# A change to a kernel

A Trainium2 kernel in raw Bass. Each change is traced through the code before it is run; then its result is given, and at the end why.

## The inputs

From the reference program:

~~~python
D_MODEL = 1024
BATCH = 1
SEQ = 1024
DEPTH = 2
DEC_BATCH = 8
DEC_SEQ = 1
PAST_LEN = 2048
PAGE_SIZE = 128
HEAD_DIM = 64
MIX_WIDTH = D_MODEL
N_HEADS = MIX_WIDTH // HEAD_DIM
H_A = N_HEADS // 2
H_B = N_HEADS - H_A
W_A = H_A * HEAD_DIM
W_B = H_B * HEAD_DIM
DILATED_PATTERNS = ((128, 1), (512, 4), (2048, 16))
WIN_MAX = max(w for w, _ in DILATED_PATTERNS)
BAND_BLOCK = 128
ROPE_THETA = 500000.0
ROT_DIM = HEAD_DIM // 4
MLSTM_CHUNK = 128
D_FF = 11 * D_MODEL // 4
CONV_W = 3
PLE_DIM = 256
RMS_EPS = 1e-6
NEG_INF = -1e30
IN_SPLITS = (W_A, 2 * W_A, 3 * W_A, 3 * W_A + W_B, 3 * W_A + 2 * W_B, 3 * W_A + 3 * W_B, 3 * W_A + 4 * W_B)
IN_COLS = 3 * W_A + 4 * W_B + 2 * H_B
kernel_name = 'dilated_mlstm_hybrid_step'
_drawn_inputs = setup_inputs
def setup_inputs(seed: int = 0) -> dict:
    key = jax.random.key(seed)
    ks = jax.random.split(key, 28)
    f32 = jnp.float32
    nrm = lambda k, shape, scale: jax.random.normal(k, shape, f32) * scale
    gain = lambda k, shape: 1.0 + 0.05 * jax.random.normal(k, shape, f32)
    w_buf = min(WIN_MAX, PAST_LEN)
    b_gates = jnp.concatenate([nrm(ks[10], (DEPTH, H_B), 0.1),
                               3.0 + 2.0 * jax.random.uniform(ks[11], (DEPTH, H_B), f32)], axis=-1)
    return {
        'x_prompt': nrm(ks[0], (BATCH, SEQ, D_MODEL), 1.0),
        'x_sample': nrm(ks[1], (DEC_BATCH, DEC_SEQ, D_MODEL), 1.0),
        'cache_win_k': nrm(ks[2], (DEPTH, DEC_BATCH, w_buf, H_A, HEAD_DIM), 1.0),
        'cache_win_v': nrm(ks[3], (DEPTH, DEC_BATCH, w_buf, H_A, HEAD_DIM), 1.0),
        'state_C': nrm(ks[4], (DEPTH, DEC_BATCH, H_B, HEAD_DIM, HEAD_DIM), 0.1),
        'state_n': nrm(ks[5], (DEPTH, DEC_BATCH, H_B, HEAD_DIM), 0.5),
        'state_m': nrm(ks[6], (DEPTH, DEC_BATCH, H_B), 0.5),
        'state_conv': nrm(ks[7], (DEPTH, DEC_BATCH, CONV_W - 1, D_FF), 1.0),
        'p_prompt': nrm(ks[8], (DEPTH, BATCH, SEQ, PLE_DIM), 1.0),
        'p_sample': nrm(ks[9], (DEPTH, DEC_BATCH, DEC_SEQ, PLE_DIM), 1.0),
        'norm_mix': gain(ks[12], (DEPTH, D_MODEL)),
        'w_in': nrm(ks[13], (DEPTH, D_MODEL, IN_COLS), D_MODEL ** -0.5),
        'q_norm': gain(ks[14], (DEPTH, HEAD_DIM)),
        'k_norm': gain(ks[15], (DEPTH, HEAD_DIM)),
        'b_gates': b_gates,
        'out_norm_a': gain(ks[16], (DEPTH, W_A)),
        'out_norm_b': gain(ks[17], (DEPTH, W_B)),
        'w_out': nrm(ks[18], (DEPTH, MIX_WIDTH, D_MODEL), MIX_WIDTH ** -0.5),
        'norm_ffn': gain(ks[19], (DEPTH, D_MODEL)),
        'w_up': nrm(ks[20], (DEPTH, D_MODEL, 2 * D_FF), D_MODEL ** -0.5),
        'conv_w': nrm(ks[21], (DEPTH, CONV_W, D_FF), CONV_W ** -0.5),
        'conv_b': nrm(ks[22], (DEPTH, D_FF), 0.02),
        'w_down': nrm(ks[23], (DEPTH, D_FF, D_MODEL), D_FF ** -0.5),
        'norm_ple': gain(ks[24], (DEPTH, D_MODEL)),
        'w_ple_gate': nrm(ks[25], (DEPTH, D_MODEL, D_MODEL), D_MODEL ** -0.5),
        'w_ple_proj': nrm(ks[26], (DEPTH, PLE_DIM, D_MODEL), PLE_DIM ** -0.5),
    }
def setup_inputs(seed=0):
    import zlib
    import numpy as np
    out = dict(_drawn_inputs(seed))
    spreads = {}
    factors = {'conv_b': 3.434, 'norm_ple': 4.709}
    for name, (base, spread) in spreads.items():
        noise = np.random.default_rng([zlib.crc32(name.encode()), seed]).standard_normal(out[name].shape)
        drawn = base * np.exp(spread * noise) if base else spread * noise
        out[name] = __import__('jax').numpy.asarray(drawn.astype(out[name].dtype))
    for name, factor in factors.items():
        out[name] = (out[name] * factor).astype(out[name].dtype)
    return out
~~~

## The kernel

This version passes the check below. Parts that the changes do not touch are left out, as marked.

~~~python
from contextlib import ExitStack
import math
import numpy as np
import concourse.bass as bass
from concourse import mybir
F32 = mybir.dt.float32
F32R = mybir.dt.float32r
I32 = mybir.dt.int32
ALU = mybir.AluOpType
ACT = mybir.ActivationFunctionType
AX = mybir.AxisListType
P = 128
# ... lines 13 to 16 left out
NB = 8
TOK = SEQ + NB
NT = SEQ // P
CH = TOK // 3
PAST = 2048
HD = 64
NH = 8
WA = NH * HD
PAIRS = NH // 2
# ... lines 26 to 29 left out
CW = 3
PLE = 256
EPS = 1e-6
SCALE = HD ** -0.5
# ... lines 34 to 41 left out
NVEC = 2 * NB + CW + 1
# ... lines 43 to 137 left out
ROUND = {3: (0, 0), 4: (0, 1), 5: (1, 0), 7: (1, 1)}
# ... lines 139 to 145 stand in the diff
    w_hi=NBLK, w_split=NBLK * PIECES, gemm_done=GEMM_ALL, vec_in=32, x_spilled=64, x_back0=16, x_back1=16, ygain_in=16, gout_in=32,
    split_hi=72, split_lo=72, sq_ready=72, sq_used=72, ss_ready=7, rstd_done=6, root_first=6, rcol_done=1,
    tile_first=6, tile_summed=6, gz_abs=1, gz_ln=1, lf_done=1, gates_read=9, z_done=72, qk_norm=12, qk_ssq=12, qk_rs=12, turned=40, q_evac=20, k_evac=20,
    s_ready=32, s_masked=64, p_done=64, t0_ready=64, t1_ready=32, pt0=64, pt1=32, o_ready=32, oc_done=32, ob_ready=32, o_read=32,
    o_exp=4, ysq_done=32, yb_done=32, ya_rs=1, ya_done=8, pz_set=1, yb_stored0=64, yb_stored1=112, z_stored0=384, z_stored1=384, gr_ready=1, rows_done=1, iw_done=4, gc_ready=1,
    uc_done=1, em_done=1, mg_stored=48, r_in=48, ib_ready=4, rb_ready=8, rm_done=8, d_done=64,
    yr_sum=2, yr_first=2, a_ready=32, sc_done=32, ws_done=32, n_ready=32, n_read=32, u_ready=32, c_upd=36, ct_ready=4, ct_done=4,
    c_stored=192, zb_in=48, mz_in=208, mo_in=16, kq_used=24, st_ready=1, sp_max=1, sp_exp=1, pj_ready=1, pj_back=1, pj_done=1,
    k_in0=192, k_in1=192, v_in0=96, v_in1=96, v_in2=96, v_in3=96, q_in0=64, q_in1=64, v_used=24, so_done=1,
    sc_exp_in=1, sc_exp=1, sa_done=1, sa_stored=16, mem_done=1, mh_stored=32, cst_in=16, cs_out=16, cst_out=32,
    ys_in=48, yt_ready=9, yn_done=9, yh_done=18, yl_done=18, yst_in0=32, yst_in1=32, yst_in2=32, yst_in3=32, wo_done=24,
    gate_read=66, conv_1=66, gelu_done=66, y_val=66, y_hi=66, y_lo=66, dn_read=264, p_in=32, pt_ready=9,
# ... lines 158 to 163 left out
def since(l):
    def at(sem, v):
        return sem, l * PER[sem.name] - FIRST.get(sem.name, 0) + v
    return at
class Steps:
    def __init__(self, eng, step):
        self.eng, self.step, self.n = eng, step, {}
    def __call__(self, ins, sem=None, wait=True):
        sem = self.step if sem is None else sem
        key = sem.name
        self.n[key] = self.n.get(key, 0) + 1
# ... lines 175 to 177 left out
def build(nc, A, O):
    with ExitStack() as ctx:
# ... lines 180 to 183 left out
        def shared(name, shape, before, stack=ctx):
# ... lines 185 to 188 left out
        lo, lof = shared("lo", [P, KT, TOK], "vectors")
# ... lines 190 to 192 left out
        ident = sb("ident", [P, P])
# ... lines 194 to 214 left out
        kvb = sb("kvb", [P, 4, WA], F32, mid)
# ... lines 216 to 240 left out
        mh = sb("mh", [P, 2, HD // 2], F32, mid)
# ... lines 242 to 256 left out
        ps = ctx.enter_context(nc.psum_tensor("ps", [P, 8, 512], F32))
# ... lines 258 to 260 left out
        Zd = nc.dram_tensor("z_scratch", [7, NB, WA], F32).ap()
# ... lines 262 to 279 left out
        z_done, qk_norm, qk_ssq, qk_rs, turned, q_evac, k_evac = [sem(n) for n in (
            "z_done", "qk_norm", "qk_ssq", "qk_rs", "turned", "q_evac", "k_evac")]
# ... lines 282 to 293 left out
        a_ready, sc_done, ws_done, n_ready, n_read, u_ready, c_upd, ct_ready, ct_done, c_stored = [sem(n) for n in (
            "a_ready", "sc_done", "ws_done", "n_ready", "n_read", "u_ready", "c_upd", "ct_ready", "ct_done", "c_stored")]
        zb_in, mz_in, mo_in = sem("zb_in"), sem("mz_in"), sem("mo_in")
        kq_used, st_ready, sp_max, sp_exp, pj_ready, pj_back, pj_done = [sem(n) for n in (
            "kq_used", "st_ready", "sp_max", "sp_exp", "pj_ready", "pj_back", "pj_done")]
# ... lines 299 to 313 left out
        ctx.enter_context(nc.allow_non_contiguous_dma(reason="small vectors"))
# ... lines 315 to 354 left out
            return early[32 * l + r:32 * l + r + n, 0:DFF]
# ... lines 356 to 366 stand in the diff
            if s >= 16:
                return lof[:, 4096 + (s - 16) * WA:4096 + (s - 15) * WA].rearrange("p (k n) -> p k n", k=4)
            return hif.rearrange("p (k n) -> p k n", k=KT)[:, 4 * (s % 2):4 * (s % 2) + 4, tok(s // 2)]
        def y_stage(t):
            if t < 2:
                return kvb[:, 2 * t:2 * t + 2, :].rearrange("p a c -> p (a c)")
# ... lines 373 to 377 left out
        def one_hot(h, n, g=0):
            return ident[32 * g:32 * g + NH, 32 * g + h:32 * g + h + 1].to_broadcast([NH, n])
# ... lines 380 to 382 left out
        def _(sp):
# ... lines 384 to 392 left out
            sp.dma_start(ident[:, :], A["c_ident"]).then_inc(ident_in, 16)
# ... lines 394 to 426 left out
            for l in range(DEPTH):
# ... lines 428 to 440 left out
                def store_pair(p):
                    z, h2, first = p % 2, p % PAIRS, 0 if p < PAIRS else 3
                    cols = slice(h2 * P, h2 * P + P)
                    if p < PAIRS:
                        sp.wait_ge(*at(qk_norm, 3 * (p + 1)))
                    sp.wait_ge(*at(z_done, (NT + 1) * (p + 1)))
                    for c in range(2):
                        sp.dma_start(Zd[first + c, :, cols], zt[0:NB, z, NT, c * P:(c + 1) * P]).then_inc(z_stored[z], 16)
                    vv = zt[0:NB, z, NT, VO:OG].rearrange("p (e d) -> p e d", e=2)[:, :, 0:HD]
                    sp.dma_start(Zd[first + 2, :, cols].rearrange("b (e d) -> b e d", e=2), vv).then_inc(z_stored[z], 16)
                    if p < PAIRS:
# ... lines 452 to 454 left out
                        for e in range(2):
                            a = VO + e * (HD + 1)
                            sp.dma_start(vo[:, :, 2 * h2 + e, :], zt[:, z, 0:NT, a:a + HD]).then_inc(z_stored[z], 16)
# ... lines 458 to 460 left out
                        sp.dma_start(vs[:, 2 * h2:2 * h2 + 2, :], vv).then_inc(z_stored[z], 16)
                def store_memory(q):
                    sp.wait_ge(*at(ct_done, q + 1))
                    cp = O["C_p"][l].rearrange("z h v k -> v (z h) k")
                    sp.dma_start(cp[:, 2 * q:2 * q + 2, :], cT[:, :].rearrange("v (h k) -> v h k", h=2)).then_inc(c_stored, 16)
                    npv = O["n_p"][l].rearrange("z h k -> (z h k)").rearrange("(q a) -> q a", a=1)
                    for e in range(2):
                        a = e * (HD + 1) + HD
                        sp.dma_start(npv[q * P + e * HD:q * P + (e + 1) * HD, :], Cst2[e * HD:(e + 1) * HD, q % 2, a:a + 1]).then_inc(c_stored, 16)
                def load_keys(i):
                    b, r = divmod(i, 3)
                    if i >= 2:
                        sp.wait_ge(*at(kq_used, i - 1))
                    if r == 0:
                        sp.dma_start(kvb[:, 2 + b % 2, :], Zd[0, b:b + 1, :].to_broadcast([P, WA])).then_inc(q_in[b % 2], 16)
                    sp.dma_start(kvb[:, i % 2, :], cached("cache_win_k", b, r)).then_inc(k_in[i % 2], 16)
# ... lines 477 to 483 left out
                def load_strips(t):
                    sp.wait_ge(*at(gemm_done, GEMM_IN + (NT + 1) * (2 * PAIRS - 1) + t + 1))
                    load_values(2 * t)
                    load_values(2 * t + 1)
# ... lines 488 to 509 left out
                for p in range(PAIRS, 2 * PAIRS - 1):
                    h2 = p % PAIRS
                    if p == PAIRS:
                        for z in range(2):
                            sp.wait_ge(*at(z_stored[z], stored_value(PAIRS - 2 + z)))
                        load_keys(0)
                        load_keys(1)
                        sp.wait_ge(*at(rows_done, 1))
                        for g in range(1, 4):
                            sp.dma_start(rowr[32 * g:32 * g + NH, :], rowr[0:NH, :]).then_inc(r_in, 16)
                        sp.dma_start(Gd[0], gz[0:NB, NT, 0:NH]).then_inc(mg_stored, 16)
# ... lines 521 to 531 stand in the diff
                            for j in range(2):
                                sp.dma_start(mg[x:P:2, j:j + 1], Gd[j].rearrange("b h -> (b h)").rearrange("(q a) -> q a", a=1)).then_inc(mz_in, 16)
                            sp.dma_start(mg[x:P:2, 2:3], A["state_m"][l].rearrange("b h -> (b h)").rearrange("(q a) -> q a", a=1)).then_inc(mz_in, 16)
                            sp.dma_start(mn[x:P:2, :], A["state_n"][l].rearrange("b h k -> (b h) k")).then_inc(mz_in, 16)
# ... lines 536 to 538 left out
                    sp.wait_ge(*at(o_exp, h2 + 1))
                    sp.dma_start(Zd[6, :, h2 * P:h2 * P + P], zt[0:NB, p % 2, NT, OG:ZW]).then_inc(z_stored[p % 2], 16)
                    sp.wait_ge(*at(yb_done, NT * (h2 + 1)))
                    yv = Yd[0:SEQ, p * P:p * P + P].rearrange("(t p) c -> p t c", p=P)
                    sp.dma_start(yv, yb[:, :, :]).then_inc(yb_stored[1], 16)
                    store_memory(h2)
                last = 2 * PAIRS - 1
# ... lines 546 to 553 stand in the diff
                sp.dma_start(mz[:, 2 * HD:2 * HD + 32], Zd[5].rearrange("b (r d) -> (b r) d", d=32)).then_inc(mz_in, 16)
                sp.dma_start(lof[:, 0:2048], A["state_C"][l].rearrange("b h (x v) k -> (b h x) (v k)", x=2)).then_inc(cst_in, 16)
# ... lines 556 to 558 left out
                sp.wait_ge(*at(rb_ready, 2 * PAIRS))
# ... lines 560 to 565 stand in the diff
                sp.dma_start(Zd[6, :, WA - P:WA], zt[0:NB, last % 2, NT, OG:ZW]).then_inc(z_stored[last % 2], 16)
                sp.wait_ge(*at(z_stored[1], stored_value(last)))
                sp.dma_start(mz[:, 2 * HD + 32:3 * HD], Zd[6].rearrange("b (r d) -> (b r) d", d=32)).then_inc(mo_in, 16)
# ... lines 569 to 573 left out
                sp.dma_start(O["C_s"][l].rearrange("b h (x v) k -> (b h x) (v k)", x=2), lof[:, 0:2048]).then_inc(cs_out, 16)
# ... lines 575 to 579 left out
                sp.dma_start(Hd.rearrange("b (r d) -> (b r) d", d=32), mh[:, 0, :]).then_inc(mh_stored, 16)
                sp.dma_start(Sd[1].rearrange("b (r d) -> (b r) d", d=32), mh[:, 1, :]).then_inc(mh_stored, 16)
# ... lines 582 to 638 left out
            sp.wait_ge(c_stored, DEPTH * PER["c_stored"])
# ... lines 640 to 688 left out
        def _(pe):
# ... lines 690 to 733 left out
            for t in range(5):
                turn_x(t)
                if t == 1:
                    n = DEPTH * 3 * KT
                    pe.wait_ge(gst_in, 16 * 3 * DEPTH)
                    nc.tensor.transpose(ps[:, 6, 0:n], gst_rows(0, n), ident[0:n, 0:n]).then_inc(vectors_turned, 1)
            pe.wait_ge(const_set, 7)
            pe.wait_ge(vectors_set, 1)
            for l in range(DEPTH):
                at = since(l)
                B = l * NBLK
                def products(p, first, last):
                    width = in_width(p)
                    for n in range(first, last):
                        t, k = divmod(n, KT)
                        i = p * (NT + 1) + t
                        if k == 0 and p:
                            if 1 <= p <= PAIRS and t == 1:
                                pe.wait_ge(*at(pt1, far(NU * (p - 1))))
                            else:
                                pe.wait_ge(*at(z_done, z_before(p, t)))
                        elif k == 0 and t >= 5:
                            pe.wait_ge(*at(z_done, t - 4 if t == 5 else t - 3))
# ... lines 757 to 786 left out
                def turn_qk(p):
                    pe.wait_ge(*at(z_done, (NT + 1) * p + NT))
# ... lines 789 to 835 left out
                def turn_back(p, qb):
                    pe.wait_ge(*at(oc_done, NT * p + qb + 1))
                    nc.tensor.transpose(ps[:, 6, P:2 * P], oa[:, :], ident[:, :]).then_inc(ob_ready, 1)
                pe.wait_ge(*at(tl_done, 0))
                for t in range(NT):
# ... lines 841 to 844 left out
                    elif l == 0 and t == 3:
                        turn_vectors()
                    elif t == 1:
# ... lines 848 to 850 left out
                pe.wait_ge(*at(z_done, 6))
# ... lines 852 to 856 left out
                pe.wait_ge(*at(z_done, NT))
                scores(0, 0)
                pe.wait_ge(*at(k_evac, 1))
                for p in range(PAIRS):
                    for u in range(NU):
# ... lines 862 to 864 left out
                        elif e and p + 1 < PAIRS:
# ... lines 866 to 897 left out
                def gate_rows():
                    for j in range(4):
                        for x in range(4):
                            t = 4 * (j % 2) + x
                            mm = nc.tensor.transpose(ps[0:NH, j, x * P:(x + 1) * P],
                                                     gz[:, t, (j // 2) * NH:(j // 2 + 1) * NH], ident[:, :])
                    mm.then_inc(gr_ready, 1)
                def gate_columns():
                    pe.wait_ge(*at(rows_done, 1))
                    for c in range(NT):
                        nc.tensor.transpose(ps[:, 4, c * NH:(c + 1) * NH], att[0:NH, c * P:(c + 1) * P],
                                            ident[0:NH, 0:NH])
                        mm = nc.tensor.transpose(ps[:, 4, 64 + c * NH:64 + (c + 1) * NH],
                                                 att[0:NH, 3 * SEQ + c * P:3 * SEQ + (c + 1) * P], ident[0:NH, 0:NH])
# ... lines 912 to 916 left out
                def turn_y(t):
# ... lines 918 to 925 left out
                    for k in range(KT):
                        mm = nc.tensor.transpose(ps[:, y_bank(t) + k // 4, (k % 4) * m:(k % 4 + 1) * m],
                                                 y_stage(t)[0:m, k * P:(k + 1) * P], ident[0:m, 0:m])
                    mm.then_inc(yt_ready, 1)
                for q in range(PAIRS):
# ... lines 931 to 935 left out
                    def kq(c):
# ... lines 937 to 941 left out
                                                  qT[r, c * P:(c + 1) * P], start=True, stop=True)
# ... lines 943 to 955 stand in the diff
                            nc.tensor.matmul(ps[0:HD, 6, :].rearrange("p (k n) -> p k n", k=4), pZ[:, a:a + HD], value_place(i), start=(i == 0), stop=(i == 23)).then_inc(v_used, 1)
# ... lines 957 to 963 left out
                    else:
# ... lines 965 to 975 stand in the diff
                    pe.wait_ge(*at(n_read, NT * q))
# ... lines 977 to 981 left out
                    next_products(done[1], done[2])
# ... lines 983 to 988 stand in the diff
                                                  row_part(2 * e + j, j), start=True, stop=True)
# ... lines 990 to 994 left out
                    for c in range(NT):
# ... lines 996 to 1003 left out
                        mm.then_inc(u_ready, 1)
# ... lines 1005 to 1011 stand in the diff
                        for e in range(2):
# ... lines 1013 to 1020 left out
                                         Cst, start=False, stop=True).then_inc(n_ready, 1)
                        if q + 1 == PAIRS:
# ... lines 1023 to 1028 stand in the diff
                    pe.wait_ge(*at(c_upd, 9 * (q + 1)))
                    for e in range(2):
                        mm = nc.tensor.transpose(ps[0:HD, turned_bank(q), e * P:(e + 1) * P], Cst[:, e * (HD + 1):e * (HD + 1) + HD], ident[:, :])
                    mm.then_inc(ct_ready, 1)
                pe.wait_ge(*at(n_read, NT * PAIRS))
                def turn_embedding(t):
# ... lines 1035 to 1041 left out
                    for k in range(2):
                        mm = nc.tensor.transpose(ps[:, t % 2, k * m:(k + 1) * m], src[:, k * P:(k + 1) * P], ident[0:m, 0:m])
# ... lines 1044 to 1046 left out
                for c in range(3):
# ... lines 1048 to 1050 left out
                    for o in range(KT):
# ... lines 1052 to 1056 left out
                        elif j >= 3:
# ... lines 1058 to 1171 left out
        def _(act):
            do = Steps(act, act_step)
            def scale_block(g, first, last):
# ... lines 1175 to 1177 left out
                for k in range(first, last):
                    w = raw[:, s, k * 256:(k + 1) * 256]
                    do(nc.scalar.activation(w, w, ACT.Identity, scale=gout[:, k:k + 1]), wait=(k + 1 == last))
# ... lines 1181 to 1204 left out
            def high(l, i, c, k):
                n = (3 * l + i) * KT + k
                do(nc.scalar.activation(hi[:, k, col(c)], X[:, k, col(c)], ACT.Identity, scale=gains[:, n:n + 1]), split_hi, wait=False)
# ... lines 1208 to 1226 left out
            for l in range(DEPTH):
                at = since(l)
                B = l * NBLK
                def z_evac(p, t):
# ... lines 1231 to 1244 left out
                    do(nc.scalar.activation(zt[0:m, z, t, 0:2 * P], src[:, 0:2 * P], ACT.Identity, scale=r), wait=False)
                    if p >= PAIRS:
                        do(nc.scalar.activation(zt[0:m, z, t, OG:ZW], src[:, 3 * P:4 * P], ACT.Identity, scale=r), wait=False)
# ... lines 1248 to 1257 left out
                def thin_scale(p):
                    z, r = p % 2, rcol[0:NB, NT:NT + 1]
                    act.wait_ge(*at(tile_summed, THIN.index(p) + 1))
                    if p >= PAIRS:
                        og = zt[0:NB, z, NT, OG:ZW]
                        do(nc.scalar.activation(og, og, ACT.Identity, scale=r), wait=False)
                    qk = zt[0:NB, z, NT, 0:2 * P]
                    do(nc.scalar.activation(qk, qk, ACT.Identity, scale=r), wait=False)
# ... lines 1266 to 1279 left out
                def probabilities(p, u):
# ... lines 1281 to 1284 left out
                    do(nc.scalar.activation(s, s, ACT.Exp, scale=SCALE, bias=nm[:, g % 2:g % 2 + 1],
                                             accum_out=dsum[:, g // 2 % 3, g % 2:g % 2 + 1]), p_done, wait=False)
# ... lines 1287 to 1297 left out
                def head_root(p, x):
# ... lines 1299 to 1301 left out
                    do(nc.scalar.activation(qs36[:, 1, hc], qs36[:, 1, hc], ACT.Exp, scale=-0.5), qk_rs, wait=False)
# ... lines 1303 to 1311 left out
                for t in range(NT + 1):
# ... lines 1313 to 1317 left out
                    elif t == NT - 1:
# ... lines 1319 to 1321 left out
                for p in range(PAIRS):
                    for u in range(NU):
# ... lines 1324 to 1335 left out
                        elif p + 1 < PAIRS:
# ... lines 1337 to 1345 left out
                        if p == 0 and u == 9:
                            act.wait_ge(*at(gz_abs, 1))
                            do(nc.scalar.activation(gt[:, :, :], gt[:, :, :], ACT.Exp, scale=-1.0))
                            do(nc.scalar.activation(gt[:, :, :], gt[:, :, :], ACT.Ln, bias=one1[:, :]), gz_ln)
                def output_gates(p):
                    act.wait_ge(*at(z_done, (NT + 1) * (p + 1)))
                    own = [zt[:, p % 2, 0:NT, OG:ZW], zt[0:NB, p % 2, NT, OG:ZW]]
                    for og in own:
                        do(nc.scalar.activation(og, og, ACT.Exp, scale=-1.0), wait=(og is own[1]))
                    for og in own:
                        do(nc.scalar.activation(og, og, ACT.Ln, bias=one1[0:og.shape[0], :]), wait=(og is own[1]))
                    for og in own:
                        do(nc.scalar.activation(og, og, ACT.Exp, scale=-1.0), o_exp if og is own[1] else None, wait=False)
                def output_squares(q, c):
                    act.wait_ge(*at(n_read, NT * q + c + 1))
                    do(nc.scalar.activation(oa[:, :], yb[:, c, :], ACT.Square, accum_out=ysq[:, q, c:c + 1]), ysq_done)
                def y_root_first(n, first, end):
                    own = slice(NT + 1 + first, NT + 1 + end)
                    act.wait_ge(*at(yr_sum, n))
                    do(nc.scalar.activation(yrs[:, own], ssq[:, own], ACT.Ln, scale=1.0 / WA, bias=eps[:, :]))
                    do(nc.scalar.activation(yrs[:, own], yrs[:, own], ACT.Exp, scale=-0.5), yr_first)
                def y_first(t):
# ... lines 1368 to 1370 left out
                    do(nc.scalar.activation(y, y, ACT.Identity, scale=yrs[:, t:t + 1]), ya_done, wait=False)
                for q in range(PAIRS):
# ... lines 1373 to 1381 left out
                    if q == 0:
# ... lines 1383 to 1385 left out
                        do(nc.scalar.activation(em[:, :, :], ps[:, 4, 64:128].rearrange("p (c h) -> p c h", c=NT), ACT.Exp, scale=-1.0), em_done)
# ... lines 1387 to 1393 left out
                    for c in range(NT):
                        do(nc.scalar.activation(att[:, 2 * SEQ + c * P:2 * SEQ + (c + 1) * P], ps[:, 3 + c // 4, (c % 4) * P:(c % 4 + 1) * P],
                                                ACT.Exp, bias=mpb[:, q, c:c + 1]), iw_done if c == NT - 1 else None, wait=False)
                    next_tiles(done[1], done[2])
                    for c in range(NT):
                        if c % 4 == 0:
                            act.wait_ge(*at(rm_done, 2 * q + c // 4 + 1))
                        for e in range(2):
                            d = att[:, e * SEQ + c * P:e * SEQ + (c + 1) * P]
                            h = 2 * q + e
# ... lines 1404 to 1411 stand in the diff
                        if c == 3 and q + 1 < PAIRS:
                            output_gates(p)
# ... lines 1414 to 1419 stand in the diff
                            scale_block(n + c // 4, 0, KT // 2)
                        elif q == 2 and c in (2, 5):
# ... lines 1422 to 1428 stand in the diff
                            scale_block(n + c // 5, 0, KT)
                        elif q + 1 == PAIRS and c == 4:
                            round_block(n, True)
                        elif q + 1 == PAIRS and c == 6:
# ... lines 1433 to 1436 left out
                        elif q + 1 == PAIRS and c == 7:
# ... lines 1438 to 1459 left out
                for c in range(3):
                    for o in range(KT):
# ... lines 1462 to 1472 left out
                        if c == 1:
                            if o == 0:
                                act.wait_ge(*at(c_stored, 48 * PAIRS))
# ... lines 1476 to 1561 left out
        def _(dve):
# ... lines 1563 to 1595 left out
            def row_square(t):
# ... lines 1597 to 1599 left out
                do(v.tensor_tensor_reduce(out=sums[0:rows(t), :], in0=x, in1=x, scale=1.0, scalar=0.0, op0=ALU.mult, op1=ALU.add,
                                          accum_out=yrs[0:rows(t), t:t + 1]), x_sum_v)
# ... lines 1602 to 1621 left out
            for l in range(DEPTH):
# ... lines 1623 to 1625 left out
                def norm_squares(p, x):
                    w = slice(3 * x, 3 * x + 3)
                    dve.wait_ge(*at(z_done, (NT + 1) * p + 3 * x + 3))
# ... lines 1629 to 1675 left out
                for t in range(NT + 1):
# ... lines 1677 to 1682 left out
                    elif t == NT - 1:
# ... lines 1684 to 1711 left out
                def masked(p, u):
# ... lines 1713 to 1722 left out
                    do(v.tensor_tensor_reduce(out=s, in0=src, in1=mask[:, SEQ - n:SEQ], scale=1.0, scalar=-3e38,
                                              op0=ALU.add, op1=ALU.max, accum_out=mx[:, e:e + 1]))
                    do(v.tensor_scalar(nm[:, g % 2:g % 2 + 1], mx[:, e:e + 1], -SCALE, None, ALU.mult), s_masked, wait=False)
# ... lines 1726 to 1745 left out
                for p in range(PAIRS):
                    for u in range(NU):
                        if u + 1 < NU:
                            masked(p, u + 1)
                        elif p + 1 < PAIRS:
# ... lines 1751 to 1770 left out
                        elif p == 0 and u == 12:
                            dve.wait_ge(*at(gz_ln, 1))
                            do(v.tensor_tensor(out=f, in0=f, in1=gt[:, :, :], op=ALU.subtract), lf_done)
                        elif u == 14:
                            y_squares(p, rowr[:, :], slice(0, 4))
                outputs_copied(PAIRS - 1, NT - 1)
                outputs(PAIRS - 1, NT - 1)
                y_squares(PAIRS - 1, rowr[:, :], slice(4, NT))
                def sample_max():
                    dve.wait_ge(*at(zb_in, 48))
                    do(v.tensor_tensor(out=sv[:, 0, :], in0=zb[:, 0, :], in1=zb[:, 1, :], op=ALU.mult))
# ... lines 1782 to 1788 stand in the diff
                    dve.wait_ge(*at(sp_exp, 1))
                    do(v.reciprocal(small[:, 12:13], small[:, 11:12]))
                    do(v.tensor_scalar(sm, sm, small[:, 12:13], None, ALU.mult), pj_ready)
                    do(v.tensor_scalar(sv[:, 0, :], zb[:, 2, :], sm[:, 384:385], None, ALU.mult))
                def sample_turned():
                    dve.wait_ge(*at(pj_back, 1))
                    dve.wait_ge(*at(pz_set, 1))
                    for r in range(3):
                        src = ps[:, 7, r * HD:(r + 1) * HD].rearrange("p (b h) -> p b h", b=NB)
                        own = lof[:, 5632 + r * WA:5632 + r * WA + NB * (HD + NH)].rearrange("p (b x) -> p b x", b=NB)[:, :, 0:NH]
                        do(v.tensor_copy(own, src), pj_done if r == 2 else None, wait=False)
# ... lines 1800 to 1802 left out
                def memory_gates():
                    dve.wait_ge(*at(mz_in, 208))
                    do(v.tensor_tensor(out=mg[:, 5:6], in0=lf_, in1=m0_, op=ALU.add))
                    do(v.tensor_tensor(out=m1_, in0=mg[:, 5:6], in1=ig_, op=ALU.max))
                    do(v.tensor_tensor(out=mg[:, 7:8], in0=mg[:, 5:6], in1=m1_, op=ALU.subtract))
                    do(v.tensor_tensor(out=mg[:, 8:9], in0=ig_, in1=m1_, op=ALU.subtract))
                    do(v.tensor_scalar(mg[:, 9:10], m1_, -1.0, None, ALU.mult), sc_exp_in)
                    do(v.tensor_scalar(mk, mk, SCALE, None, ALU.mult))
                    do(v.tensor_tensor(out=mt[:, :], in0=mq, in1=mk, op=ALU.mult))
                    do(v.tensor_reduce(out=mg[:, 12:13], in_=mt[:, :], axis=AX.X, op=ALU.add))
                    do(v.tensor_tensor(out=mt[:, :], in0=mq, in1=mn[:, :], op=ALU.mult))
                    do(v.tensor_reduce(out=mg[:, 13:14], in_=mt[:, :], axis=AX.X, op=ALU.add))
                def memory_keys():
                    dve.wait_ge(*at(sc_exp, 1))
                    do(v.tensor_tensor(out=mg[:, 12:13], in0=mg[:, 12:13], in1=ws_, op=ALU.mult))
                    do(v.scalar_tensor_tensor(out=mg[:, 13:14], in0=mg[:, 13:14], scalar=iw_, in1=mg[:, 12:13], op0=ALU.mult, op1=ALU.add))
                    do(v.scalar_tensor_tensor(out=mg[:, 14:15], in0=mg[:, 13:14], scalar=-1.0, in1=em_, op0=ALU.mult, op1=ALU.max))
                    do(v.tensor_tensor(out=mg[:, 13:14], in0=mg[:, 13:14], in1=mg[:, 14:15], op=ALU.max))
                    do(v.reciprocal(mg[:, 13:14], mg[:, 13:14]))
# ... lines 1822 to 1832 stand in the diff
                    do(v.tensor_scalar(mk, mk, ws_, None, ALU.mult))
                    do(v.scalar_tensor_tensor(out=mn[:, :], in0=mn[:, :], scalar=iw_, in1=mk, op0=ALU.mult, op1=ALU.add))
                    do(v.tensor_tensor(out=Ct, in0=mv.unsqueeze(2).to_broadcast([P, 32, HD]), in1=mk.unsqueeze(1).to_broadcast([P, 32, HD]), op=ALU.mult))
                    do(v.scalar_tensor_tensor(out=Cs, in0=Cs, scalar=iw_, in1=Ct, op0=ALU.mult, op1=ALU.add), mem_done)
# ... lines 1837 to 1859 left out
                for q in range(PAIRS):
# ... lines 1861 to 1891 left out
                    def queries_scaled():
# ... lines 1893 to 1897 left out
                        if q > 1:
                            dve.wait_ge(*at(c_stored, 48 * (q - 1)))
# ... lines 1900 to 1902 left out
                    def prepare(c):
# ... lines 1904 to 1910 left out
                        do(v.scalar_tensor_tensor(out=ws, in0=kz, scalar=SCALE, in1=dmat[:, :, c, P - 1:P].to_broadcast([P, 2, HD]),
# ... lines 1912 to 1914 left out
                        do(v.scalar_tensor_tensor(out=scs, in0=ps[:, 0:2, 0:P], scalar=SCALE,
# ... lines 1916 to 1933 left out
                    def store_turned():
                        if q:
                            dve.wait_ge(*at(c_stored, 48 * q))
# ... lines 1937 to 1939 left out
                    def sample_keys(i):
                        b, r = divmod(i, 3)
                        dve.wait_ge(*at(k_in[i % 2], 16 * (i // 2 + 1)))
                        dve.wait_ge(*at(q_in[b % 2], 16 * (b // 2 + 1)))
                        kv = kvb[:, i % 2, :]
                        do(v.tensor_tensor(out=kv, in0=kv, in1=kvb[:, 2 + b % 2, :], op=ALU.mult))
                        do(v.tensor_reduce(out=sall[:, r, b, :], in_=kv.rearrange("p (h d) -> p h d", h=NH), axis=AX.X, op=ALU.add), kq_used)
# ... lines 1947 to 1949 left out
                    dve.wait_ge(*at(yb_stored[1], 16 * p))
                    for c in range(NT):
                        if last and c + 1 < NT:
                            prepare(c + 1)
                        finish(c)
                        if not last:
                            if c + 1 < NT:
                                prepare(c + 1)
                            else:
                                tile_sum(p + 1)
# ... lines 1960 to 1980 stand in the diff
                                normalise(t)
# ... lines 1982 to 2056 left out
                def up_step(i, n):
# ... lines 2058 to 2060 left out
                    bias = cvec[:, l, f, 2 * NB + CW:NVEC]
# ... lines 2062 to 2071 left out
                    do(v.tensor_scalar(y, w[:, 2:CH + 2], tap[2], bias, ALU.mult, ALU.add))
# ... lines 2073 to 2176 left out
def constants():
    f = np.float32
    ident = np.eye(P, dtype=f)
# ... lines 2180 to 2214 left out
~~~

## The check

Each version is built for the chip and then run in the instruction-level simulator with its race detector on. The run must end, and the outputs must be finite and agree with the reference within bounds. A version can fail by a data race, a semaphore race, a deadlock, NaN or inf, wrong values, a read of memory that it has not written, or a refusal by the build. The simulator fills memory that was never written with NaN and refuses most reads of bytes that still belong to an earlier tile. The race detector takes semaphore waits and drains, with what follows from them, as order. Queue order serves between TensorE's matmuls and transposes, except in the row-tile case below; on another engine it does not order a compute instruction's write after an earlier compute instruction's read, whatever the distance. It also counts as data races, when nothing orders them, two engines on one PSUM bank and 32-partition quadrant, reads included; two matmuls from different row tiles of one tiling mode into one bank and quadrant; and two Pool instructions in which different Q7 cores both read or both write the same 16 partitions, the cores being counted from each operand's start partition. A wait on an engine's compute instruction covers its earlier compute instructions. Most reads of SBUF or PSUM bytes last written under another tensor's name are refused, padding included.

## Change 1, to the kernel above

~~~diff
--- before.py
+++ after.py
@@ -139,7 +139,10 @@
 def y_bank(t):
     return 2 if t % 2 or t == NT else 0
 EARLY = 26
-STRIPS = {2: (0, 1, 2), 3: (3,), 4: (4,), 5: (5,), 7: (6, 7)}
+KEYS = (0, 1, 3, 4, 6, 7, 9, 10, 12)
+def keys_of(q, c):
+    return range(12 * q + KEYS[c], 12 * q + KEYS[c + 1]) if q < 2 else ()
+VALUES = (0, 3, 6, 10, 14, 18, 21, 24, 24)
 def tiles(first, last):
     return [t for t in range(NT + 1) if first < KT * (t + 1) <= last]
 PER = dict(
@@ -356,11 +359,11 @@
         def gst_rows(a, n=KT):
             return early[a:a + n, DFF:DFF + P]
         Cs, Ct = [lof[:, j * 2048:(j + 1) * 2048].rearrange("p (v k) -> p v k", k=HD) for j in (0, 1)]
-        sm = lof[0:HD, 7168:7168 + 385]
+        sm = kvb[0:HD, 0, 0:385]
         pZ = lof[:, 5632:5632 + 3 * WA]
         sown = kT[0:HD, 0:WA].rearrange("p (h d) -> p h d", h=NH)
-        zb = lof[0:HD, 7760:7760 + 3 * HD].rearrange("p (s d) -> p s d", s=3)
-        small = lof[0:HD, 7960:7960 + 16]
+        zb = kvb[0:HD, 1, 0:3 * HD].rearrange("p (s d) -> p s d", s=3)
+        small = kvb[0:HD, 2, 0:16]
         sall = att[:, 3840:3840 + 3 * HD].rearrange("p (r b h) -> p r b h", r=3, b=NB)
         def value_place(i):
             s = i % 19
@@ -521,11 +524,15 @@
                         sp.dma_start(Gd[1], gz[0:NB, NT, NH:2 * NH]).then_inc(mg_stored, 16)
                         m_row = att[0:NH, 3 * SEQ + SEQ - 1:4 * SEQ]
                         sp.dma_start(O["m_p"][l].rearrange("z h -> h z"), m_row).then_inc(mg_stored, 16)
-                    for i in range(max(2, NT * h2), NT * (h2 + 1)):
-                        load_keys(i)
-                        if h2 == PAIRS - 2:
-                            for t in STRIPS.get(i - NT * h2, ()):
-                                load_strips(t)
+                    if h2 < 2:
+                        for i in range(max(2, 12 * h2), 12 * (h2 + 1)):
+                            load_keys(i)
+                    else:
+                        sp.wait_ge(*at(kq_used, 3 * NB))
+                        for j in range(3):
+                            sp.dma_start(zb[:, j, :], Zd[j].rearrange("b (h d) -> (b h) d", d=HD)).then_inc(zb_in, 16)
+                        for t in range(NT):
+                            load_strips(t)
                     if h2 == 1:
                         sp.wait_ge(*at(mg_stored, 48))
                         for x in range(2):
@@ -546,8 +553,6 @@
                 sp.wait_ge(*at(gemm_done, GEMM_OUT))
                 sp.wait_ge(*at(z_stored[0], stored_value(last - 1)))
                 sp.wait_ge(*at(z_stored[1], stored_value(last - 2) + 48))
-                for j in range(3):
-                    sp.dma_start(zb[:, j, :], Zd[j].rearrange("b (h d) -> (b h) d", d=HD)).then_inc(zb_in, 16)
                 for x in range(2):
                     for j in range(2):
                         sp.dma_start(mz[x:P:2, j * HD:(j + 1) * HD], Zd[3 + j].rearrange("b (h d) -> (b h) d", d=HD)).then_inc(mz_in, 16)
@@ -560,6 +565,8 @@
                 sp.dma_start(heads[:, :], A["c_heads"]).then_inc(ygain_in, 16)
                 sp.wait_ge(*at(yb_stored[0], 16 * PAIRS))
                 sp.wait_ge(*at(yb_stored[1], 16 * last))
+                sp.wait_ge(*at(pj_back, 1))
+                sp.wait_ge(*at(pj_done, 1))
                 for t in range(3):
                     load_y(t)
                 sp.wait_ge(*at(o_exp, PAIRS))
@@ -943,13 +950,14 @@
                         mm.then_inc(a_ready, 1)
                     def sample_turn():
                         pe.wait_ge(*at(pj_ready, 1))
+                        pe.wait_ge(*at(z_done, 2 * PAIRS * (NT + 1)))
                         for r in range(3):
                             mm = nc.tensor.transpose(ps[:, 7, r * HD:(r + 1) * HD], sm[:, r * P:(r + 1) * P], ident[0:HD, 0:HD])
                         mm.then_inc(pj_back, 1)
                     def sample_values(c):
-                        if c == 3:
+                        if c == 0:
                             pe.wait_ge(*at(pj_done, 1))
-                        for i in range(*((0, 5, 10, 18, 24, 24)[c - 3:c - 1])) if c >= 3 else ():
+                        for i in range(VALUES[c], VALUES[c + 1]):
                             b, r = divmod(i, 3)
                             a = r * WA + b * HD
                             pe.wait_ge(*at(v_in[i // 6], 96))
@@ -965,11 +973,6 @@
                         next_products(0, 6)
                         pe.wait_ge(*at(c_upd, 9 * q))
                     turn_qk(p)
-                    if q + 1 == PAIRS:
-                        pe.wait_ge(*at(kq_used, 3 * NB))
-                        for r in range(3):
-                            mm = nc.tensor.transpose(ps[0:HD, 6, r * P:(r + 1) * P], sall[:, r, :, :].rearrange("p b h -> p (b h)"), ident[:, :])
-                        mm.then_inc(st_ready, 1)
                     done = (6, 10, 14) if q else (EARLY, EARLY + 2, EARLY + 4)
                     next_products(done[0], done[1])
                     pe.wait_ge(*at(r_in, 48))
@@ -983,6 +986,8 @@
                     pe.wait_ge(*at(q_evac, turned_value(p, 1)))
                     pe.wait_ge(*at(k_evac, turned_value(p, 1)))
                     pe.wait_ge(*at(ct_done, q))
+                    if q + 1 == PAIRS:
+                        pe.wait_ge(*at(sp_max, 1))
                     for j in range(2):
                         for e in range(2):
                             mm = nc.tensor.matmul(ps[:, ((0, 1), (2, 5))[e][j], :], one_hot(2 * q + e, P, 2 * e + j),
@@ -1005,7 +1010,7 @@
                         pe.wait_ge(*at(sc_done, g + 1))
                         if q + 1 == PAIRS and c + 1 < NT:
                             kq(c + 1)
-                        if q + 1 == PAIRS and c == 2:
+                        if q + 1 == PAIRS and c == 0:
                             sample_turn()
                         if c >= 2:
                             pe.wait_ge(*at(n_read, g - 1))
@@ -1023,6 +1028,11 @@
                             sample_values(c)
                         elif c + 1 < NT:
                             kq(c + 1)
+                        if q + 2 == PAIRS and c == 0:
+                            pe.wait_ge(*at(kq_used, 3 * NB))
+                            for r in range(3):
+                                mm = nc.tensor.transpose(ps[0:HD, 0, (r + 1) * P:(r + 2) * P], sall[:, r, :, :].rearrange("p b h -> p (b h)"), ident[:, :])
+                            mm.then_inc(st_ready, 1)
                     if q + 1 == PAIRS:
                         pe.wait_ge(*at(n_read, NT * PAIRS - 1))
                         turn_y(1)
@@ -1404,8 +1414,6 @@
                             do(nc.scalar.activation(d, d, ACT.Exp, bias=uc[:, c, h:h + 1]), d_done, wait=False)
                     next_tiles(done[2], ahead_b(q, 0))
                     if q + 1 == PAIRS:
-                        act.wait_ge(*at(sp_max, 1))
-                        do(nc.scalar.activation(sm, sm, ACT.Exp, scale=SCALE, bias=small[:, 10:11], accum_out=small[:, 11:12]), sp_exp)
                         output_gates(p)
                     for c in range(NT):
                         next_tiles(ahead_b(q, c), ahead_b(q, c + 1))
@@ -1414,6 +1422,9 @@
                         if c:
                             output_squares(q, c - 1)
                         n = B + 2 * (p + 2)
+                        if q + 2 == PAIRS and c == 2:
+                            act.wait_ge(*at(sp_max, 1))
+                            do(nc.scalar.activation(sm, sm, ACT.Exp, scale=SCALE, bias=small[:, 10:11], accum_out=small[:, 11:12]), sp_exp)
                         if q < 2 and c == 2:
                             round_pair(p + 2)
                         elif q == 2 and c in (1, 4):
@@ -1422,7 +1433,7 @@
                             scale_block(n + c // 5, KT // 2, KT)
                         elif q == 2 and c in (3, 6):
                             round_block(n + c // 6, True)
-                        if q + 1 == PAIRS and c == 2:
+                        if q + 1 == PAIRS and c == 1:
                             act.wait_ge(*at(sc_exp_in, 1))
                             do(nc.scalar.activation(mg[:, 7:10], mg[:, 7:10], ACT.Exp), sc_exp)
                         elif q + 1 == PAIRS and c in (3, 5):
@@ -1782,7 +1793,7 @@
                     do(v.tensor_reduce(out=small[:, 4:5], in_=sv[:, 0, :], axis=AX.X, op=ALU.add))
                     do(v.tensor_scalar(sm[:, 384:385], small[:, 4:5], float(np.log(3.0) / SCALE), None, ALU.add))
                     dve.wait_ge(*at(st_ready, 1))
-                    do(v.tensor_copy(sm[:, 0:384], ps[0:HD, 6, 0:384]))
+                    do(v.tensor_copy(sm[:, 0:384], ps[0:HD, 0, P:P + 384]))
                     do(v.tensor_reduce(out=small[:, 4:5], in_=sm, axis=AX.X, op=ALU.max))
                     do(v.tensor_scalar(small[:, 10:11], small[:, 4:5], -SCALE, None, ALU.mult), sp_max)
                 def sample_weights():
@@ -1822,11 +1833,13 @@
                     dve.wait_ge(*at(cst_in, 16))
                     do(v.tensor_tensor(out=Ct, in0=Cs, in1=mq.unsqueeze(1).to_broadcast([P, 32, HD]), op=ALU.mult))
                 def memory_output():
-                    h, y = mh[:, 0, :], mh[:, 1, :]
+                    h = mh[:, 0, :]
                     do(v.tensor_reduce(out=h, in_=Ct, axis=AX.X, op=ALU.add))
                     do(v.tensor_scalar(h, h, iw_, None, ALU.mult))
                     do(v.scalar_tensor_tensor(out=h, in0=mv, scalar=mg[:, 12:13], in1=h, op0=ALU.mult, op1=ALU.add))
                     do(v.tensor_scalar(h, h, mg[:, 13:14], None, ALU.mult))
+                def memory_gated():
+                    h, y = mh[:, 0, :], mh[:, 1, :]
                     dve.wait_ge(*at(mo_in, 16))
                     do(v.tensor_tensor(out=y, in0=h, in1=mo, op=ALU.mult))
                 def memory_update():
@@ -1960,21 +1973,25 @@
                                 store_turned()
                             if q == 0 and c == 1:
                                 rsqrt(yrs[:, 0:NT], yt2[:, 0:NT], ssq[:, 0:NT], WA, ya_rs)
-                            sample_keys(NT * q + c)
+                            for i in keys_of(q, c):
+                                sample_keys(i)
+                            if q + 2 == PAIRS and c == 1:
+                                sample_max()
+                            elif q + 2 == PAIRS and c == 3:
+                                sample_weights()
                         elif c == 0:
-                            sample_max()
+                            sample_turned()
                         elif c == 1:
-                            sample_weights()
+                            memory_gates()
                         elif c == 2:
-                            sample_turned()
-                            memory_gates()
+                            memory_keys()
                         elif c == 3:
-                            memory_keys()
+                            memory_output()
                         elif c == 4:
-                            memory_output()
+                            memory_update()
                         elif c == 5:
                             y_sums(0, 5)
-                            memory_update()
+                            memory_gated()
                         elif c == 6:
                             y_root(1, 0, 5)
                             for t in range(3):
~~~

### Trace

**Step 1. Hunks in order.**
1. `STRIPS` goes; `KEYS`, `keys_of`, `VALUES` arrive.
2. `sm`, `zb`, `small` move from `lof` to `kvb` slots 0, 1, 2, partitions 0..63.
3. SP: 12 key loads in each of h2 = 0 and 1; at h2 = 2 a wait on `kq_used`, three `zb` loads, eight `load_strips`.
4. SP: the old `zb` loads go.
5. SP: waits on `pj_back` and `pj_done` before `load_y`.
6. PE: `sample_turn` waits `z_done` 72; `sample_values` starts at c = 0, split by `VALUES`.
7. PE: the transposes of `sall` leave the head of q = 3 (bank 6).
8. PE: a wait on `sp_max` before the row matmuls of q = 3.
9. PE: `sample_turn` moves from c = 2 to c = 0.
10. PE: the transposes of `sall` return at q = 2, c = 0, into `ps[0:HD, 0, 128:512]`, bank 0.
11. ACT: the exponential over `sm` moves to q = 2, c = 2; the `sc_exp` block moves from c = 2 to c = 1.
12. DVE: `sample_max` copies from bank 0; `memory_output` is split; the schedule shifts.

**Step 2. Key counts.** `KEYS` has nine entries, so c = 0..7 gives 1, 2, 1, 2, 1, 2, 1, 2 = 12 per q, and q = 0, 1 cover 0..23. SP loads 0 and 1, then 2..11 at h2 = 0 and 12..23 at h2 = 1. `load_keys(11)` waits `kq_used` 10, which `sample_keys(9)` gives at q = 0, c = 6. `load_keys(23)` waits 22, given by `sample_keys(21)` at q = 1, c = 6.
Could SP and DVE block each other? At q = 1, c = 7, DVE's `store_turned` waits `c_stored` 48, issued by `store_memory(0)` at the end of h2 = 0, before the loads of h2 = 1. `store_memory(0)` waits `ct_done` 1, from q = 0, c = 7. No cycle appears in the printed lines.

**Step 3. The new places in `kvb`.** `sm` uses 385 of 512 columns, `zb` 192, `small` 16, all under the name `kvb`. Does `zb` land on keys still being read? SP waits `kq_used` 24 first, and that increment sits on the last reduce of `sample_keys(23)`. Do DVE's writes to `small` and `sm` follow its own earlier reads of slots 2 and 0? `sample_max` begins with `dve.wait_ge(*at(zb_in, 48))`, and those DMAs follow `kq_used` 24, so a semaphore chain orders them. Three DMAs of 16 make 48.
`zb` reads `Zd[0..2]`, stored by pairs 0..3; at p == PAIRS, SP waited on both `z_stored` for pairs 2 and 3.

**Step 4. Reuse by `load_y`.** `y_stage(0)` and `y_stage(1)` cover all four slots. PE's last read of `sm` carries `pj_back`. DVE's reads of `zb`, `sm` and `small` in `sample_weights` (q = 2, c = 3) precede `pj_done` (q = 3, c = 0), and a wait on it covers earlier DVE instructions. ACT's exponential precedes DVE's wait on `sp_exp`. Those two added waits order the overwrite.

**Step 5. q = 3.** PE at c = 0: `sc_done`, `kq(1)`, `sample_turn`, the products ending in `n_ready`, then `sample_values(0)` waiting `pj_done`. DVE: `prepare(1)`, `finish(0)`, then `sample_turned`, which waits `pj_back`. Each side's need is issued earlier by the other. `z_done` 72 shows that bank 7's tile evacuations are complete. `VALUES` runs 0..24, so `start` falls at i = 0 and `stop` at i = 23 (c = 6). The lines that set `pz_set` are left out.

**Step 6. The new transposes into bank 0, q = 2.** The order PE issues at c = 0 is:
- `elif c + 1 < NT: kq(c + 1)`, so `kq(1)`, ending in `mm.then_inc(a_ready, 1)`;
- `pe.wait_ge(*at(kq_used, 3 * NB))`, met by q = 1's DVE work;
- three transposes into `ps[0:HD, 0, (r + 1) * P:(r + 2) * P]`, the last raising `st_ready`.

DVE at q = 2, c = 0 is not `last`: it runs `finish(0)`, then `prepare(1)`, whose score instruction reads `in0=ps[:, 0:2, 0:P]`. That is banks 0 and 1 on all 128 partitions.
Columns 0..127 and 128..511 do not overlap in bytes. Is that enough? The Trainium skill's PSUM page makes the hazard the bank and 32-partition quadrant, not the address: a TensorE write against a VectorE read of one bank and quadrant collides even at disjoint columns. Both touch bank 0, quadrants 0 and 1.

Does anything order the two? DVE may read once `kq(1)` has raised `a_ready`, and the transposes come after that increment, so the wait does not cover them. In the other direction, PE's only printed wait between `kq(1)` and the transposes is `kq_used` 24, raised in q = 1, before `prepare(1)`. PE's next wait on `sc_done` is at the top of c = 1, after the transposes. DVE's wait on `st_ready` is inside `sample_max` at c = 1, after `prepare(1)`. Some lines of `prepare` are left out, but the diff puts no new wait there. The pair is unordered.

**Step 7. The read back.** DVE at c = 1 runs `finish(1)`, `prepare(2)`, then `sample_max`, which copies `ps[0:HD, 0, P:P + 384]`. PE at c = 2 passes `sc_done` once `prepare(2)` is done, and `n_read` g - 1 rests on an earlier `finish`; `kq(3)` then writes bank 0. No printed wait on `sp_max` stands before it: the new one is at q = 3. This looks like a second unordered pair, though some lines between are left out.

**Step 8. ACT's moves.** At q = 2, c = 2 ACT waits `sp_max` from DVE's c = 1; `sample_weights` at c = 3 waits `sp_exp`. `memory_gates` at c = 1 of q = 3 gives `sc_exp_in`, ACT answers in its own c = 1, and `memory_keys` at c = 2 waits `sc_exp`. This chain runs forward.

**Step 9. Weighing.** The key schedule, the `kvb` aliasing and the q = 3 chain hold on the printed lines. The transposes of `sall` in bank 0, issued behind `kq(1)`'s `a_ready`, meet DVE's score read of the same bank and quadrants with no semaphore either way. This arises in the first layer at q = 2, c = 0, ahead of the pair in step 7. The forecast is a data race reported as a PSUM bank conflict.

Verdict before the run: it fails with a data race (chance of passing: 5 in 100).

### Result

The version failed with a data race.

~~~text
PsumBankConflict: PSUM bank conflict (core 0): DVE READ(ps) and the earlier PE WRITE(ps) both use PSUM bank 0, partitions 0-31, and nothing orders them: the earlier instruction is PE instruction #2670 and engine DVE is only synchronized with PE instructions through #2667.
Prior Instruction I-6614 :  PE Matmult out=[dt.float32@ps_set+384:[[4096, 64], [1, 128]]] in=[dt.float32@ident_set:[[128, 128], [1, 128]], dt.float32@att_set+3968:[[4096, 128], [1, 64]]] start_tensor_calc=True stop_tensor_calc=True is_transpose=True tile_size=(128, 64) tile_position=(0, 0)  update:S[st_ready]++1
Current Instruction I-29960 : DVE TensorScalarPtr wait:S[a_ready]>=18 out=[dt.float32@att_set+3328:[[4096, 128], [1, 256]]] in=[dt.float32@ps_set:[[4096, 128], [512, 2], [1, 128]], 0.125, dt.float32@att_set+128:[[4096, 128], [1024, 2], [1, 128]]] op0=AluOpType.mult reverse0=False op1=AluOpType.mult reverse1=False apply_transpose=False is_tensor_scalar_addr=False is_scalar_tensor_tensor=True is_tensor_tensor_scan=False negate_second_output=False  update:S[sc_done]++1
~~~

## Trying a fix

Step 6 found this fault. PE #2670 is the last `sall` transpose (+384, `st_ready`), and DVE's score read waits only on `a_ready` 18, reached through #2667. PE needs that read's `sc_done`, g + 2. Step 7's pair is mended too: `kq(3)` waits on `sp_max`.

~~~diff
--- before.py
+++ after.py
@@ -1028,6 +1028,9 @@
                             sample_values(c)
                         elif c + 1 < NT:
+                            if q + 2 == PAIRS and c == 2:
+                                pe.wait_ge(*at(sp_max, 1))
                             kq(c + 1)
                         if q + 2 == PAIRS and c == 0:
+                            pe.wait_ge(*at(sc_done, g + 2))
                             pe.wait_ge(*at(kq_used, 3 * NB))
                             for r in range(3):
~~~

`prepare(1)` raises `sc_done` to 18, so its read of bank 0 precedes the transposes; `sp_max` puts the copy in `sample_max` before `kq(3)`. Neither wait closes a cycle: `prepare(1)` needs `kq(1)`, already issued, and `sample_max` needs `st_ready` from c = 0 and `zb_in`. The remaining risk is a fault this one hid, in the moved q = 3 work, bank 6 or `kvb`, where lines are left out. Passing is somewhat likelier than not. Chance of passing: 66 in 100.

The patched version passed the check.

The run confirms that the two waits together pass the check; neither was tested alone, and the patched version was not run on a chip. The patch cures the fault: `sc_done` g + 2 puts the transposes after `prepare(1)`'s read. It gives up their overlap with that read. `kq(3)` now waits until `sp_max`, which comes two DVE instructions after the bank 0 copy that it has to follow. The moved work of the change stays.

## Why change 1 failed

The rule that decides the case is the checker's, and the Trainium skill's PSUM page gives it too: order is owed by bank and 32-partition quadrant, so disjoint columns do not help. Before the change the transposes of `sall` went to bank 6, at the head of q = 3, away from the score reads in banks 0 and 1.

A run on the chip could go wrong when the two overlap: the page records a TensorE write against a VectorE read at disjoint columns as a collision with wrong data and error 1004.

The trace in hindsight. Step 6 decided it, and named the instruction pair that the message prints. The count behind it is 16 increments of `a_ready` from q = 0 and 1, then `kq(0)` and `kq(1)`.

Step 7 named a second pair, `sample_max`'s copy at c = 1 against `kq(3)`, and allowed for left-out lines. The printed waits do leave it open: `sc_done` 19 covers `prepare(2)`, which precedes the copy, and `n_read` 17 rests on `finish(0)`. No run reported it, as the first conflict ended the failing run, so whether a left-out wait already ordered it is not shown. The patched version orders it with the wait on `sp_max` 1. Step 5 left the setter of `pz_set` open.

To carry over. When matmuls or transposes move into spare columns of a PSUM bank that another engine reads, check by bank and quadrant that semaphores order each write and read one way or the other, and see whether the new writes come after the increment that releases the reader.
